# A change to a kernel

A Trainium2 kernel in Tile for eight cores. Each change is traced through the code before it is run; then its result is given, and at the end why.

## The inputs

From the reference program:

~~~python
D_MODEL = 2048
BATCH = 1
SEQ = 128
DEPTH = 1
DEC_BATCH = 1
DEC_SEQ = 512
PAST_LEN = 128
GRID_W = 64
N_HEADS = 8
QK_NOPE_DIM = 128
ROPE_DIM = 64
V_DIM = 128
KV_RANK = 256
ATTN_W = N_HEADS * V_DIM
CONV_W = D_MODEL - ATTN_W
CONV_K = 3
Q_COLS = N_HEADS * (QK_NOPE_DIM + ROPE_DIM)
IN_COLS = Q_COLS + KV_RANK + ROPE_DIM + 3 * CONV_W
D_FF = -(-8 * D_MODEL // (3 * 256)) * 256
Q_BLOCK = 128
ROPE_THETA = 10000.0
EPS = 1e-6
kernel_name = "hybrid_mla_shortconv_diffusion_step"
_drawn_inputs = setup_float32
def setup_float32(seed: int = 0) -> dict:
    key = jax.random.key(0)
    ks = jax.random.split(key, 24)
    f32 = jnp.float32
    def nrm(k, shape, s=1.0):
        return jax.random.normal(k, shape, f32) * s
    def gain(k, shape):
        return 1.0 + 0.05 * jax.random.normal(k, shape, f32)
    return {
        'x_prompt': nrm(ks[0], (BATCH, SEQ, D_MODEL)),
        'x_sample': nrm(ks[1], (DEC_BATCH, DEC_SEQ, D_MODEL)),
        'cache_ckv': nrm(ks[2], (DEC_BATCH, DEPTH, PAST_LEN, KV_RANK)),
        'cache_krope': nrm(ks[3], (DEC_BATCH, DEPTH, PAST_LEN, ROPE_DIM)),
        'c': nrm(ks[4], (DEC_BATCH, D_MODEL)),
        'c_ctx': nrm(ks[5], (D_MODEL,)),
        'w_ada': nrm(ks[6], (DEPTH, D_MODEL, 6 * D_MODEL), 0.5 * D_MODEL ** -0.5),
        'b_ada': nrm(ks[7], (DEPTH, 6 * D_MODEL), 0.02),
        'g_norm1': gain(ks[8], (DEPTH, D_MODEL)),
        'w_in': nrm(ks[9], (DEPTH, D_MODEL, IN_COLS), D_MODEL ** -0.5),
        'g_kv': gain(ks[10], (DEPTH, KV_RANK)),
        'w_uk': nrm(ks[11], (DEPTH, KV_RANK, N_HEADS, QK_NOPE_DIM), KV_RANK ** -0.5),
        'w_uv': nrm(ks[12], (DEPTH, KV_RANK, N_HEADS, V_DIM), KV_RANK ** -0.5),
        'w_conv': nrm(ks[13], (DEPTH, CONV_K, CONV_W), CONV_K ** -0.5),
        'g_attn_out': gain(ks[14], (DEPTH, ATTN_W)),
        'g_conv_out': gain(ks[15], (DEPTH, CONV_W)),
        'w_out': nrm(ks[16], (DEPTH, D_MODEL, D_MODEL), D_MODEL ** -0.5),
        'g_norm2': gain(ks[17], (DEPTH, D_MODEL)),
        'w_gate_up': nrm(ks[18], (DEPTH, D_MODEL, 2 * D_FF), D_MODEL ** -0.5),
        'w_down': nrm(ks[19], (DEPTH, D_FF, D_MODEL), D_FF ** -0.5),
        'g_final': gain(ks[20], (D_MODEL,)),
    }
def setup_float32(seed=0):
    import zlib
    import numpy as np
    out = dict(_drawn_inputs(seed))
    spreads = {}
    factors = {'cache_krope': 3.351, 'g_attn_out': 5.654, 'g_conv_out': 5.62, 'g_norm2': 4.099}
    for name, (base, spread) in spreads.items():
        noise = np.random.default_rng([zlib.crc32(name.encode()), seed]).standard_normal(out[name].shape)
        drawn = base * np.exp(spread * noise) if base else spread * noise
        out[name] = __import__('jax').numpy.asarray(drawn.astype(out[name].dtype))
    for name, factor in factors.items():
        out[name] = (out[name] * factor).astype(out[name].dtype)
    return out
def setup_inputs():
    return {k: jnp.asarray(v).astype(jnp.bfloat16) for k, v in setup_float32(0).items()}
~~~

## The kernel

This version passes the check below.

~~~python
import numpy as np
import ml_dtypes
from concourse import mybir
import concourse.bass as bass
BF = mybir.dt.bfloat16
F32 = mybir.dt.float32
AF = mybir.ActivationFunctionType
ALU = mybir.AluOpType
AX = mybir.AxisListType
EPS = 1e-6
ALL8 = ("core_a", "core_b", "hbm")
GROUPS = [list(range(8))]
SCALE = float((128 + 64) ** -0.5)
def input_shard_spec():
    return {
        "x_sample": (None, ALL8, None),
        "x_prompt": (None, ALL8, None),
        "g_norm1": (None, ALL8),
        "g_norm2": (None, ALL8),
        "g_attn_out": (None, ALL8),
        "g_conv_out": (None, ALL8),
        "w_conv": (None, None, ALL8),
        "w_uk": (None, None, ALL8, None),
        "w_uv": (None, None, ALL8, None),
        "w_out": (None, None, ALL8),
        "w_down": (None, ALL8, None),
    }
def _constants():
    bf = ml_dtypes.bfloat16
    ident = np.eye(128, dtype=np.float32)
    rot = np.zeros((128, 3, 64), np.float32)
    for d in range(32):
        rot[d + 32, 0, d] = -1.0
        rot[d, 0, d + 32] = 1.0
        rot[64 + d + 32, 1, d] = -1.0
        rot[64 + d, 1, d + 32] = 1.0
    for d in range(64):
        rot[64 + d, 2, d] = 1.0
    wide = np.zeros((128, 48), np.float32)
    for p in range(128):
        wide[p, 16 + p % 16] = 1.0
    selg = np.zeros((128, 2, 2, 128), np.float32)
    for r in range(8):
        for m in range(2):
            for g in range(2):
                selg[r * 4 + m * 2 + g, g, m, 16 * r:16 * r + 16] = 1.0
    cb = np.concatenate([ident, rot.reshape(128, 192), wide, selg.reshape(128, 512)], axis=1).astype(bf)
    rows = np.repeat(np.arange(8, dtype=np.float32), 64)
    cols = np.tile(np.arange(64, dtype=np.float32), 8)
    inv = (np.float32(10000.0) ** (-np.arange(16, dtype=np.float32) / np.float32(16))).astype(np.float32)
    ang = np.concatenate([rows[:, None] * inv, cols[:, None] * inv], axis=-1).astype(np.float32)
    cs, sn = np.cos(ang).T, np.sin(ang).T
    cf = np.zeros((128, 1024 + 128), np.float32)
    cf[0:64, 0:512] = np.concatenate([cs, cs], 0)
    cf[0:64, 512:1024] = np.concatenate([sn, sn], 0)
    p = np.arange(128)
    cf[:, 1024:] = (p[:, None] % 16 == p[None, :] % 16) / 2048.0
    return cb, cf
def kernel(tc, ins, outs):
    nc = tc.nc
    PE, ACT, DVE, PL, SP = nc.tensor, nc.scalar, nc.vector, nc.gpsimd, nc.sync
    cb_np, cf_np = _constants()
    cb_d = nc.inline_tensor(cb_np, name="cb_d")
    cf_d = nc.inline_tensor(cf_np, name="cf_d")
    def dep(inst, after):
        tc.add_manual_dep(inst.ins, after.ins.name,
                          mybir.DependencyInfo(mybir.DependencyClass.Sync, mybir.DependencyReason.DATA),
                          reason="pace")
    with tc.sbuf_pool(name="sb", bufs=1) as pool, \
         tc.psum_pool(name="psb", bufs=3) as psb, tc.psum_pool(name="pss", bufs=2) as pss, \
         tc.manual_schedule():
        top = [0]
        def at(name, shape, dt, off):
            return pool.tile(shape, dt, name=name, offset=off)
        def nbytes(shape, dt):
            n = 1
            for s in shape[1:]:
                n *= s
            n *= 4 if dt == F32 else 2
            return (n + 63) // 64 * 64
        class Region:
            def __init__(self, size):
                self.base = top[0]
                self.size = size
                top[0] += size
                self.cur = 0
            def reset(self):
                self.cur = 0
            def __call__(self, name, shape, dt):
                t = at(name, shape, dt, self.base + self.cur)
                self.cur += nbytes(shape, dt)
                assert self.cur <= self.size, (name, self.cur, self.size)
                return t
        def big():
            return psb.tile([128, 1024], F32, name="big")
        def small(shape, dt):
            return pss.tile(shape, dt, name="small")
        R1 = Region(47104)
        R1b = Region(32768)
        R2 = Region(46 * 1024)
        RM = Region(20480)
        RY = Region(20608)
        RP = Region(212800 - top[0])
        cb = RP("cb", [128, 880], BF)
        ident = cb[:, 0:128]
        rotm = cb[:, 128:320].rearrange("p (a d) -> p a d", a=3)
        wide = cb[:, 320:368]
        selg = cb[:, 368:880].rearrange("p (g m q) -> p g m q", g=2, m=2)
        ones_c = RP("ones_c", [128, 1], BF)
        ones_h = RP("ones_h", [8, 128], BF)
        ones_d = RP("ones_d", [8, 128], BF)
        mhalf = RP("mhalf", [128, 1], F32)
        eps_t = RP("eps_t", [128, 1], F32)
        vecT = RP("vecT", [128, 21], F32)
        xr = RP("xr", [128, 2, 8, 80], BF)
        sgc = RP("sgc", [128, 32], F32)
        cT = RP("cT", [128, 2, 16], BF)
        blk = RP("blk", [128, 2, 2, 2], F32)
        modg = RP("modg", [128, 8, 8], F32)
        modT = RP("modT", [128, 3, 2, 2], F32)
        g2c = RP("g2c", [128, 4], BF)
        g2row = RP("g2row", [4, 128], BF)
        g2all = RP("g2all", [32, 128], BF)
        G2 = RP("G2", [128, 2, 256], F32)
        gF = RP("gF", [128, 256], BF)
        gkv = RP("gkv", [80, 256], BF)
        st = RP("st", [128, 64], F32)
        wo = RP("wo", [128, 16, 256], BF)
        x2 = RP("x2", [128, 2, 640], F32)
        X2o = RP("X2o", [128, 5, 256], BF)
        Rn = RP("Rn", [128, 640], F32)
        rowc = RP("rowc", [1, 640], BF)
        rowa = RP("rowa", [1, 640], BF)
        rowy = RP("rowy", [1, 640], BF)
        rg_c = RP("rg_c", [8, 640], BF)
        rg_a = RP("rg_a", [8, 640], BF)
        rg_y = RP("rg_y", [8, 640], BF)
        crow = RP("crow", [32, 128], BF)
        cg = RP("cg", [128, 8, 2, 80], BF)
        yl0 = [RP("yl0A", [128, 384], BF), RP("yl0B", [128, 258], BF)]
        yl1 = RP("yl1", [128, 642], BF)
        sqt = RP("sqt", [128, 640], BF)
        bias = RP("bias", [128, 8], F32)
        ga2 = RP("ga2", [128, 2, 2], F32)
        cn_out = RP("cn_out", [128, 256], BF)
        kn_out = RP("kn_out", [128, 64], BF)
        ada1 = [R1(f"ada1_{a}", [128, 16, 256], BF) for a in range(2)]
        x_own = R1("x_own", [80, 2048], BF)
        xhat = R1("xhat", [80, 2048], BF)
        wckv = R1("wckv", [128, 16, 320], BF)
        wq = R1("wq", [128, 16, 256], BF)
        adaX = [ada1[0], ada1[1], at("ada_2", [128, 16, 256], BF, R1.base + 24576), at("ada_5", [128, 16, 256], BF, R1.base + 24576 + 10240)]
        ckT = at("ckT", [128, 2, 640], BF, R1.base + 16384 + 4096)
        hown = R1("hown", [128, 16, 80], BF)
        wcv = [R1b(f"wcv{i}", [128, 16, 128], BF) for i in range(3)]
        hg = [R1b(f"hg{i}", [128, 8, 4, 80], BF) for i in range(4)]
        TA = 384
        SEGA, SEGB = ((0, 384),), ((384, 512), (512, 640))
        mc = [RM("mcA", [128, 8, 384], BF), RM("mcB", [128, 8, 256], BF)]
        ma = [RM("maA", [128, 8, 384], BF), RM("maB", [128, 8, 256], BF)]
        yg0 = [RY("yg0A", [128, 8, 384], BF), RY("yg0B", [128, 8, 258], BF)]
        yg1 = RY("yg1", [128, 8, 642], BF)
        def tok(pair, r, lo, hi):
            return pair[0][:, r, lo:hi] if lo < TA else pair[1][:, r, lo - TA:hi - TA]
        rowsA = R2("rowsA", [14, 128], BF)
        rowsB = R2("rowsB", [7, 128], BF)
        ckc = R2("ckc", [128, 256], BF)
        krc = R2("krc", [128, 64], BF)
        wuk = R2("wuk", [128, 2, 128], BF)
        wuv = R2("wuv", [128, 2, 128], BF)
        ckcT = R2("ckcT", [128, 2, 128], BF)
        cn = R2("cn", [80, 256], BF)
        cnT = R2("cnT", [128, 2, 80], BF)
        qn = R2("qn", [128, 640], BF)
        qr = R2("qr", [64, 640], BF)
        tall = R2("tall", [128, 512], BF)
        kT = R2("kT", [128, 768], BF)
        krT = R2("krT", [64, 768], BF)
        krT_end = R2.cur
        V = R2("V", [128, 6, 128], BF)
        cos_f = R2("cos_f", [64, 1024], F32)
        cosT, sinT = cos_f[0:64, 0:512], cos_f[0:64, 512:1024]
        bsel = RP("bsel", [128, 128], F32)
        P = [R2(f"P{i}", [128, 640], BF) for i in range(5)]
        PT = R2("PT", [128, 5, 512], BF)
        PTp = R2("PTp", [128, 128], BF)
        xTo = R2("xTo", [128, 16, 80], BF)
        oa = [R2("oaA", [128, 384], BF), R2("oaB", [128, 256], BF)]
        cvr = R2("cvr", [128, 640], BF)
        cvs = [R2("cvsA", [128, 384], BF), R2("cvsB", [128, 256], BF)]
        ta = R2("ta", [64, 512], F32)
        tb = R2("tb", [64, 512], F32)
        us = R2("us", [128, 640], F32)
        zp = R2("zp", [128, 643], F32)
        yc = R2("yc", [128, 641], F32)
        pid = SP.partition_id()
        ACT.dma_start(out=x_own[0:64, :], in_=ins["x_sample"][0])
        ACT.dma_start(out=x_own[64:80, :], in_=ins["x_prompt"][0])
        ACT.dma_start(out=cb[:], in_=cb_d[:, :])
        PL.dma_start(out=crow[0:16, :], in_=ins["c_ctx"].rearrange("(k p) -> k p", p=128))
        PL.dma_start(out=crow[16:32, :], in_=ins["c"][0].rearrange("(k p) -> k p", p=128))
        ACT.preload_act_table_set("natural_log_exp_and_others")
        PL.memset(eps_t[:], EPS)
        PL.memset(mhalf[:], -0.5)
        PL.memset(ones_c[:], 1.0)
        PL.memset(ones_h[:], 1.0 / 1024)
        PL.memset(ones_d[:], 1.0 / 2048)
        PL.memset(zp[:, 0:1], 0.0)
        PL.memset(zp[:, 513:514], 0.0)
        PL.memset(zp[:, 642:643], 0.0)
        def ada_src(a, k0, k1):
            return ins["w_ada"][0, k0 * 128:k1 * 128, bass.ds(pid * 256 + a * 2048, 256)].rearrange("(k p) n -> p k n", p=128)
        GN1, BAD, GN2, GAT, GCV, WCV = 0, 2, 14, 16, 17, 18
        for a in (1, 0):
            for h in range(2):
                SP.dma_start(out=ada1[a][:, 8 * h:8 * h + 8, :], in_=ada_src(a, 8 * h, 8 * h + 8))
            if a == 1:
                SP.dma_start(out=rowsA[0:2, :], in_=ins["g_norm1"][0].rearrange("(m p) -> m p", p=128))
                b6 = ins["b_ada"][0].rearrange("(a q) -> a q", a=6)
                for m in range(2):
                    SP.dma_start(out=rowsA[2 + 6 * m:8 + 6 * m, :], in_=b6[:, bass.ds(pid * 256 + m * 128, 128)])
        def w_in_src(c0, n, dyn, k0=0, k1=16):
            c = bass.ds(pid * dyn + c0, n) if dyn else slice(c0, c0 + n)
            return ins["w_in"][0, k0 * 128:k1 * 128, c].rearrange("(k p) n -> p k n", p=128)
        def ld_wq(k0, k1):
            return SP.dma_start(out=wq[:, k0:k1, :], in_=w_in_src(0, 256, 192, k0, k1))
        ld_wq(0, 8)
        ld_wq(8, 12)
        def rsq(dst, src, tmp):
            n = src.shape[0]
            ACT.activation(tmp, src, AF.Ln, bias=eps_t[0:n, :])
            ACT.activation(dst, tmp, AF.Exp, scale=-0.5)
        def warm(n, cols=512):
            pw = small([128, 512], F32)
            for _ in range(n):
                PE.matmul(pw[:, 0:cols], lhsT=ident, rhs=cb[:, 0:cols], start=True, stop=True)
        ACT.activation(xhat[:], x_own[:], AF.Square, scale=float(2048 ** -0.5), accum_out=st[0:80, 0:1])
        rsq(st[0:80, 1:2], st[0:80, 0:1], st[0:80, 1:2])
        for h in range(2):
            px = small([128, 8, 80], BF)
            for k in range(8):
                PE.transpose(px[:, k, :], x_own[:, (8 * h + k) * 128:(8 * h + k + 1) * 128], ident[0:80, 0:80])
            DVE.tensor_copy(xTo[:, 8 * h:8 * h + 8, :], px[:])
        pt = small([128, 32], BF)
        PE.transpose(pt[:], crow[:], ident[0:32, 0:32])
        ACT.activation(sgc[:], pt[:], AF.Exp, scale=-1.0)
        DVE.tensor_scalar(xhat[:], x_own[:], st[0:80, 1:2], None, ALU.mult)
        DVE.tensor_scalar(sgc[:], sgc[:], 1.0, None, ALU.add)
        DVE.reciprocal(sgc[:], sgc[:])
        DVE.tensor_tensor(cT[:].rearrange("p g k -> p (g k)"), pt[:], sgc[:], ALU.mult)
        ACT.dma_start(out=rowsB[0:2, :], in_=ins["g_norm2"][0].rearrange("(m p) -> m p", p=128))
        ACT.dma_start(out=rowsB[2:3, :], in_=ins["g_attn_out"][:, :])
        ACT.dma_start(out=rowsB[3:4, :], in_=ins["g_conv_out"][:, :])
        ACT.dma_start(out=rowsB[4:7, :], in_=ins["w_conv"][0])
        pm = big()
        pmv = pm[:].rearrange("p (m x) -> p m x", m=2)
        def ada_mm(a, h):
            for m in range(2):
                for k in range(8 * h, 8 * h + 8):
                    PE.matmul(pmv[:, m, 2 * a:2 * a + 2], lhsT=ada1[a][:, k, m * 128:(m + 1) * 128], rhs=cT[:, :, k],
                              start=(k == 0), stop=(k == 15))
        for h in range(2):
            px = small([128, 8, 80], BF)
            for k in range(8):
                PE.transpose(px[:, k, :], xhat[:, (8 * h + k) * 128:(8 * h + k + 1) * 128], ident[0:80, 0:80])
            DVE.tensor_copy(hown[:, 8 * h:8 * h + 8, :], px[:])
        ada_mm(1, 0)
        ada_mm(1, 1)
        pt = small([128, 14], BF)
        PE.transpose(pt[:], rowsA[:], ident[0:14, 0:14])
        DVE.tensor_copy(vecT[:, 0:14], pt[:])
        ada_mm(0, 0)
        ada_mm(0, 1)
        warm(16)
        def bcol(a):
            return vecT[:, BAD:BAD + 12].rearrange("p (m a) -> p m a", m=2)[:, :, a].unsqueeze(2).broadcast_to([128, 2, 2])
        DVE.tensor_tensor(blk[:, :, 0, :], pmv[:, :, 2:4], bcol(1), ALU.add)
        DVE.scalar_tensor_tensor(blk[:, :, 0, :], blk[:, :, 0, :], 1.0,
                                 vecT[:, GN1:GN1 + 2].unsqueeze(2).broadcast_to([128, 2, 2]), ALU.add, ALU.mult)
        blk_done = DVE.tensor_tensor(blk[:, :, 1, :], pmv[:, :, 0:2], bcol(0), ALU.add)
        cc_cm = tc.collective(
            replica_groups=GROUPS, sems=20,
            shared_outs=[modg[:]] + [t[:] for t in hg] + [xr[:], cg[:], rg_c[:], rg_a[:], rg_y[:], g2all[:], X2o[:], yg1[:]]
            + [t[:] for t in mc + ma + yg0])
        cc = cc_cm.__enter__()
        sem = iter(cc.sems)
        def send(out, in_, **kw):
            s = next(sem)
            n = cc.remote_dma_broadcast_einops(out, in_, remote_sem=s, **kw)
            cc.wait_inc(s, n, acquire=[out])
        send(modg[:], blk[:].rearrange("p m a g -> p (m a g)"), repeat="R p x -> S p R x")
        mv = modg[:].rearrange("p r (m a g) -> p (r m) a g", m=2, a=2)
        mods = []
        for c in range(4):
            n = 4
            for g, lo, hi in ((1, 0, 64), (0, 64, 80)):
                k = 4 * c
                hv = hown[:, k:k + n, lo:hi]
                DVE.tensor_tensor(hv, hv, mv[:, k:k + n, 0, g].unsqueeze(2).broadcast_to([128, n, hi - lo]), ALU.mult)
                last = DVE.tensor_tensor(hv, hv, mv[:, k:k + n, 1, g].unsqueeze(2).broadcast_to([128, n, hi - lo]), ALU.add)
            mods.append(last)
            send(hg[c][:], hown[:, 4 * c:4 * c + 4, :], repeat="R p k t -> S p R k t")
        def ld_wckv(h, after):
            dep(SP.dma_start(out=wckv[:, 8 * h:8 * h + 8, :], in_=w_in_src(1536, 320, 0, 8 * h, 8 * h + 8)), after)
        ld_wckv(0, blk_done)
        dep(ld_wq(12, 16), mods[0])
        ld_wckv(1, mods[2])
        for h in range(2):
            PL.tensor_copy(wq[:, 8 * h:8 * h + 8, 192:256], wckv[:, 8 * h:8 * h + 8, 256:320])
        def ld_conv(i, after=None):
            for h in range(2):
                d = SP.dma_start(out=wcv[i][:, 8 * h:8 * h + 8, :], in_=w_in_src(1856 + 1024 * i, 128, 128, 8 * h, 8 * h + 8))
                if after is not None:
                    dep(d, after)
        ld_conv(2, mods[3])
        SP.dma_start(out=gkv[:], in_=ins["g_kv"][0:1, :].broadcast_to([80, 256]))
        SP.dma_start(out=cos_f[:], in_=cf_d[0:64, 0:1024])
        def hs(k, prompt):
            t = hg[k // 4]
            return t[:, :, k % 4, 64:80] if prompt else t[:, :, k % 4, 0:64]
        def step(ps, w, c0, k):
            PE.matmul(ps[:, 0:512], lhsT=w[:, k, c0:c0 + 128], rhs=hs(k, 0), start=(k == 0), stop=(k == 15))
            return PE.matmul(ps[:, 512:640], lhsT=w[:, k, c0:c0 + 128], rhs=hs(k, 1), start=(k == 0), stop=(k == 15))
        def part(ps, w, k0, k1, c0=0):
            for k in range(k0, k1):
                last = step(ps, w, c0, k)
            return last
        pq, pr = big(), big()
        pck = small([80, 256], F32)
        def ckv(k0, k1):
            for k in range(k0, k1):
                PE.matmul(pck[:], lhsT=hown[:, k, :], rhs=wckv[:, k, 0:256], start=(k == 0), stop=(k == 15))
        for c in range(3):
            part(pq, wq, 4 * c, 4 * c + 4)
            if c == 2:
                ckv(0, 8)
            part(pr, wq, 4 * c, 4 * c + 4, 128)
        part(pq, wq, 12, 16)
        pr_last = part(pr, wq, 12, 16, 128)
        pt = small([128, 7], BF)
        PE.transpose(pt[:], rowsB[:], ident[0:7, 0:7])
        DVE.tensor_copy(vecT[:, 14:21], pt[:])
        ACT.copy(qn[:], pq[:, 0:640])
        ACT.copy(tall[:], pr[:, 0:512])
        DVE.tensor_copy(qr[:, 512:640], pr[0:64, 512:640])
        DVE.tensor_copy(krT[:, 640:768], pr[64:128, 512:640])
        ld_conv(1, pr_last)
        SP.dma_start(out=ckc[:], in_=ins["cache_ckv"][0, 0])
        SP.dma_start(out=krc[:], in_=ins["cache_krope"][0, 0])
        SP.dma_start(out=wuk[:], in_=ins["w_uk"][0, :, 0, :].rearrange("(k p) n -> p k n", p=128))
        SP.dma_start(out=wuv[:], in_=ins["w_uv"][0, :, 0, :].rearrange("(k p) n -> p k n", p=128))
        ckv(8, 16)
        ACT.activation(cn[:], pck[:], AF.Square, scale=float(256 ** -0.5), accum_out=st[0:80, 2:3])
        rsq(st[0:80, 3:4], st[0:80, 2:3], st[0:80, 3:4])
        DVE.scalar_tensor_tensor(cn[:], pck[:], st[0:80, 3:4], gkv[:], ALU.mult, ALU.mult)
        pu = big()
        u_mid = part(pu, wcv[2], 0, 8)
        pcT = small([128, 2, 80], BF)
        for r in range(2):
            PE.transpose(pcT[:, r, :], cn[:, r * 128:(r + 1) * 128], ident[0:80, 0:80])
        cn_ev = DVE.tensor_copy(cnT[:], pcT[:])
        send(cg[:], cnT[:], repeat="R p k t -> S p R k t")
        send(xr[:], xTo[:], rearrange="R p (S k) t -> S p k R t")
        ld_conv(0, cn_ev)
        prot = small([64, 512], F32)
        PE.matmul(prot[:], lhsT=rotm[:, 0, :], rhs=tall[:], start=True, stop=True)
        DVE.tensor_tensor(ta[:], prot[:], sinT, ALU.mult)
        DVE.tensor_tensor(tb[:], tall[0:64, :], cosT, ALU.mult)
        DVE.tensor_tensor(qr[:, 0:512], ta[:], tb[:], ALU.add)
        part(pu, wcv[2], 8, 11)
        for r in range(2):
            DVE.tensor_copy(ckT[:, r, 0:512].rearrange("p (r t) -> p r t", r=8), cg[:, :, r, 0:64])
            DVE.tensor_copy(ckT[:, r, 512:640].rearrange("p (r t) -> p r t", r=8), cg[:, :, r, 64:80])
        pc = small([128, 3, 128], BF)
        for r in range(2):
            PE.transpose(pc[:, r, :], ckc[:, r * 128:(r + 1) * 128], ident)
        PE.transpose(pc[0:64, 2, :], krc[:], ident)
        DVE.tensor_copy(ckcT[:], pc[:, 0:2, :])
        DVE.tensor_copy(krT[:, 512:640], pc[0:64, 2, :])
        prot = small([128, 512], F32)
        PE.matmul(prot[:], lhsT=cb[:, 192:320], rhs=tall[:], start=True, stop=True)
        DVE.tensor_tensor(ta[:], prot[0:64, :], sinT, ALU.mult)
        DVE.tensor_tensor(tb[:], prot[64:128, :], cosT, ALU.mult)
        DVE.tensor_tensor(krT[:, 0:512], ta[:], tb[:], ALU.add)
        u_end = part(pu, wcv[2], 11, 16)
        ACT.copy(us[:], pu[:, 0:640])
        def ld_ada(a, buf, after):
            for h in range(2):
                dep(SP.dma_start(out=adaX[buf][:, 8 * h:8 * h + 8, :], in_=ada_src(a, 8 * h, 8 * h + 8)), after)
        ld_ada(2, 0, u_end)
        ld_ada(4, 1, u_end)
        def scores(i):
            s = big() if i < 4 else small([128, 512], F32)
            if i < 4:
                q0, segs = i * 128, ((0, 512), (512, 640))
            else:
                q0, segs = 512, ((640, 768),)
            o = segs[0][0]
            for a, b in segs:
                PE.matmul(s[:, a - o:b - o], lhsT=qn[:, q0:q0 + 128], rhs=kT[:, a:b], start=True, stop=False)
                PE.matmul(s[:, a - o:b - o], lhsT=qr[:, q0:q0 + 128], rhs=krT[:, a:b], start=False, stop=True)
            n = segs[-1][1] - o
            c = 8 + 4 * i
            DVE.reduce_max(st[:, c:c + 1], s[:, 0:n], axis=AX.X)
            DVE.tensor_scalar(st[:, c + 1:c + 2], st[:, c:c + 1], -SCALE, None, ALU.mult)
            ACT.activation(P[i][:, 0:n], s[:, 0:n], AF.Exp, bias=st[:, c + 1:c + 2], scale=SCALE, accum_out=st[:, c + 2:c + 3])
        def snorm(i):
            n, c = (640 if i < 4 else 128), 8 + 4 * i
            DVE.reciprocal(st[:, c + 3:c + 4], st[:, c + 2:c + 3])
            DVE.tensor_scalar(P[i][:, 0:n], P[i][:, 0:n], st[:, c + 3:c + 4], None, ALU.mult)
        def transp(i):
            if i < 4:
                pp = small([128, 5, 128], BF)
                for t in range(5):
                    PE.transpose(pp[:, t, :], P[i][:, t * 128:(t + 1) * 128], ident)
                ACT.copy(PT[:, :, i * 128:(i + 1) * 128], pp[:])
            else:
                pp = small([128, 128], BF)
                PE.transpose(pp[:], P[4][:, 0:128], ident)
                ACT.copy(PTp[:], pp[:])
        pk = big()
        for r in range(2):
            PE.matmul(pk[:, 0:512], lhsT=wuk[:, r, :], rhs=ckT[:, r, 0:512], start=(r == 0), stop=(r == 1))
        for r in range(2):
            PE.matmul(pk[:, 512:640], lhsT=wuk[:, r, :], rhs=ckcT[:, r, :], start=(r == 0), stop=(r == 1))
        for r in range(2):
            PE.matmul(pk[:, 640:768], lhsT=wuk[:, r, :], rhs=ckT[:, r, 512:640], start=(r == 0), stop=(r == 1))
        ACT.copy(kT[:], pk[:, 0:768])
        pcg = big()
        g_mid = part(pcg, wcv[1], 0, 4)
        pv = big()
        for i in range(6):
            for r in range(2):
                l = ckcT[:, r, :] if i == 4 else ckT[:, r, (0 if i < 4 else 512) + (i % 5) * 128:(0 if i < 4 else 512) + (i % 5) * 128 + 128]
                PE.matmul(pv[:, i * 128:(i + 1) * 128], lhsT=l, rhs=wuv[:, r, :], start=(r == 0), stop=(r == 1))
        ACT.copy(V[:].rearrange("p i d -> p (i d)"), pv[:, 0:768])
        scores(0)
        part(pcg, wcv[1], 4, 9)
        scores(1)
        snorm(0)
        g_end = part(pcg, wcv[1], 9, 16)
        transp(0)
        ld_ada(3, 2, g_mid)
        for h in range(2):
            dep(SP.dma_start(out=wo[:, 8 * h:8 * h + 8, :], in_=ins["w_out"][0, 1024 * h:1024 * h + 1024, :].rearrange("(k p) n -> p k n", p=128)), g_end)
        guG = at("guG", [128, 16, 256], BF, R1b.base + 4096)
        guU = at("guU", [128, 16, 256], BF, R1b.base + 12288)
        def gu_src(i, c0, n, k0, k1):
            return ins["w_gate_up"][0, k0 * 128:k1 * 128, bass.ds(pid * 704 + i * 5632 + c0, n)].rearrange("(k p) n -> p k n", p=128)
        for h in range(2):
            SP.dma_start(out=guG[:, 8 * h:8 * h + 8, :], in_=gu_src(0, 0, 256, 8 * h, 8 * h + 8))
        DVE.tensor_tensor(zp[:, 1:513], pcg[:, 0:512], us[:, 0:512], ALU.mult)
        DVE.tensor_tensor(zp[:, 514:642], pcg[:, 512:640], us[:, 512:640], ALU.mult)
        scores(2)
        snorm(1)
        ACT.activation(yc[:], zp[:, 0:641], AF.Copy, scale=vecT[:, WCV:WCV + 1])
        def rowsum(row, sqs):
            pw = small([1, 512], F32)
            pw2 = small([1, 128], F32)
            for i, q in enumerate(sqs):
                PE.matmul(pw[:], lhsT=ones_c[:], rhs=q[:, 0:512], start=(i == 0), stop=(i == len(sqs) - 1))
                PE.matmul(pw2[:], lhsT=ones_c[:], rhs=q[:, 512:640], start=(i == 0), stop=(i == len(sqs) - 1))
            ev = ACT.copy(row[:, 0:512], pw[:])
            DVE.tensor_copy(row[:, 512:640], pw2[:])
            return ev
        def ada_run(pm, n, buf):
            for m in range(2):
                for k in range(16):
                    PE.matmul(pm[:, m, n, :], lhsT=adaX[buf][:, k, m * 128:(m + 1) * 128], rhs=cT[:, :, k],
                              start=(k == 0), stop=(k == 15))
        def ada_fin(pm, n, a):
            return DVE.tensor_tensor(modT[:, n, :, :], pm[:, :, n, :], bcol(a), ALU.add)
        pbg = big()
        part(pbg, wcv[0], 0, 5)
        transp(1)
        snorm(2)
        DVE.scalar_tensor_tensor(yc[:], zp[:, 1:642], vecT[:, WCV + 1:WCV + 2], yc[:], ALU.mult, ALU.add)
        DVE.scalar_tensor_tensor(yc[:], zp[:, 2:643], vecT[:, WCV + 2:WCV + 3], yc[:], ALU.mult, ALU.add)
        part(pbg, wcv[0], 5, 10)
        transp(2)
        part(pbg, wcv[0], 10, 16)
        gcv = vecT[:, GCV:GCV + 1]
        DVE.tensor_tensor(cvr[:, 0:384], pbg[:, 0:384], yc[:, 0:384], ALU.mult)
        DVE.tensor_scalar(cvs[0][:], cvr[:, 0:384], gcv, None, ALU.mult)
        DVE.tensor_tensor(cvr[:, 384:512], pbg[:, 384:512], yc[:, 384:512], ALU.mult)
        DVE.tensor_tensor(cvr[:, 512:640], pbg[:, 512:640], yc[:, 513:641], ALU.mult)
        DVE.tensor_scalar(cvs[1][:], cvr[:, 384:640], gcv, None, ALU.mult)
        for i in range(2):
            send(mc[i][:], cvs[i][:], repeat="R p t -> S p R t")
        ACT.activation(sqt[:], cvr[:], AF.Square)
        scores(3)
        scores(4)
        po = big()
        def pv_mm(lo, hi):
            for t in range(5):
                PE.matmul(po[:, lo:hi], lhsT=V[:, t, :], rhs=PT[:, t, lo:hi], start=(t == 0), stop=(t == 4))
        gat = vecT[:, GAT:GAT + 1]
        pv_mm(0, 384)
        snorm(4)
        snorm(3)
        DVE.tensor_scalar(oa[0][:], po[:, 0:384], gat, None, ALU.mult)
        rowsum(rowc, [sqt])
        send(rg_c[:], rowc[:], repeat="R p t -> S (R p) t")
        send(ma[0][:], oa[0][:], repeat="R p t -> S p R t")
        pmb = big()
        pm = pmb[:, 0:12].rearrange("p (m n g) -> p m n g", m=2, n=3)
        ada_run(pm, 0, 0)
        transp(4)
        ada_run(pm, 1, 1)
        transp(3)
        ada_run(pm, 2, 2)
        for n, a in enumerate((2, 4, 3)):
            ada_fin(pm, n, a)
        warm(2)
        pv_mm(384, 512)
        PE.matmul(po[:, 512:640], lhsT=V[:, 5, :], rhs=PTp[:], start=True, stop=True)
        ACT.activation(cvr[:], po[:, 0:640], AF.Square)
        DVE.tensor_scalar(oa[1][:], po[:, 384:640], gat, None, ALU.mult)
        pc = small([128, 2, 128], BF)
        for r in range(2):
            PE.transpose(pc[:, r, :], ckT[:, r, 512:640], ident)
        DVE.tensor_copy(cn_out[:], pc[:].rearrange("p r n -> p (r n)"))
        pc = small([128, 64], BF)
        PE.transpose(pc[:], krT[:, 640:768], ident[0:64, 0:64])
        DVE.tensor_copy(kn_out[:], pc[:])
        R2.cur = krT_end
        Rb = R2("Rb", [128, 2, 640], F32)
        U = R2("U", [128, 2, 640], F32)
        Tc = R2("Tc", [128, 640], F32)
        Ty = R2("Ty", [128, 640], F32)
        v0 = R2("v0", [128, 640], F32)
        gs2 = R2("gs2", [128, 2, 2], F32)
        vv = R2("vv", [128, 640], F32)
        x2b = R2("x2b", [128, 2, 640], BF)
        X2t = R2("X2t", [128, 5, 256], BF)
        sqy = [R2(f"sqy{m}", [128, 640], BF) for m in range(2)]
        def rstd(dst, rg, ones):
            for lo, hi in ((0, 512), (512, 640)):
                pb = small([128, hi - lo], F32)
                PE.matmul(pb[:], lhsT=ones[:], rhs=rg[:, lo:hi], start=True, stop=True)
                ACT.activation(dst[:, lo:hi], pb[:], AF.Ln, bias=eps_t[:])
            ACT.activation(dst, dst, AF.Exp, scale=-0.5)
        def wout(ps, m, src, base, segs, r0=0, r1=8):
            for r in range(r0, r1):
                w = wo[:, base + r, m * 128:(m + 1) * 128]
                for lo, hi in segs:
                    PE.matmul(ps[:, lo:hi], lhsT=w, rhs=tok(src, r, lo, hi), start=(r == 0 and not (lo == 384 and len(segs) == 3)),
                              stop=(r == 7 and not (lo == 0 and len(segs) == 3)))
        groups = ((1, 0, 512), (0, 512, 640))
        def seg(ap, g):
            return ap.rearrange("p (r t) -> p r t", r=8)
        def conv_fin(m, pa):
            DVE.tensor_tensor(U[:, m, :], pa[:, 0:640], Rb[:, 1, :], ALU.mult)
        def xv(m, g):
            return xr[:, m, :, 0:64] if g else xr[:, m, :, 64:80]
        def x2_out(m):
            ACT.activation(sqy[m][:], x2[:, m, :], AF.Square)
            ACT.copy(x2b[:, m, :], x2[:, m, :])
        DVE.scalar_tensor_tensor(modT[:, 1, :, :], modT[:, 1, :, :], 1.0,
                                 vecT[:, GN2:GN2 + 2].unsqueeze(2).broadcast_to([128, 2, 2]), ALU.add, ALU.mult)
        DVE.tensor_tensor(gs2[:], modT[:, 0, :, :], modT[:, 1, :, :], ALU.mult)
        DVE.tensor_copy(yl0[1][:, 256:258], modT[:, 2, 0, :])
        DVE.tensor_copy(yl1[:, 640:642], modT[:, 2, 1, :])
        pa = big()
        wout(pa, 0, mc, 8, SEGA)
        rowa_ev = rowsum(rowa, [cvr])
        send(rg_a[:], rowa[:], repeat="R p t -> S (R p) t")
        send(ma[1][:], oa[1][:], repeat="R p t -> S p R t")
        wout(pa, 0, mc, 8, SEGB)
        rstd(Rb[:, 1, :], rg_c, ones_h)
        conv_fin(0, pa)
        for g, lo, hi in groups:
            DVE.scalar_tensor_tensor(seg(Tc[:, lo:hi], g), seg(U[:, 0, lo:hi], g), modT[:, 0, 0, g:g + 1], xv(0, g), ALU.mult, ALU.add)
        for g, lo, hi in groups:
            DVE.tensor_scalar(Ty[:, lo:hi], Tc[:, lo:hi], modT[:, 1, 0, g:g + 1], None, ALU.mult)
        pa1 = big()
        wout(pa1, 1, mc, 8, SEGA)
        rstd(Rb[:, 0, :], rg_a, ones_h)
        pa0 = big()
        wout(pa0, 0, ma, 0, SEGA)
        wout(pa0, 0, ma, 0, SEGB)
        wout(pa1, 1, mc, 8, SEGB)
        for b, segs in ((0, ((1, 0, 384),)), (1, ((1, 384, 512), (0, 512, 640)))):
            lo, hi = segs[0][1], segs[-1][2]
            DVE.tensor_tensor(v0[:, lo:hi], pa0[:, lo:hi], Rb[:, 0, lo:hi], ALU.mult)
            for g, a, e in segs:
                y0_ev = DVE.scalar_tensor_tensor(yl0[b][:, a - lo:e - lo], v0[:, a:e], gs2[:, 0, g:g + 1], Ty[:, a:e], ALU.mult, ALU.add)
            send(yg0[b][:], yl0[b][:], repeat="R p t -> S p R t")
        conv_fin(1, pa1)
        pa = big()
        wout(pa, 1, ma, 0, SEGA + SEGB)
        DVE.tensor_tensor(vv[:], pa[:, 0:640], Rb[:, 0, :], ALU.mult)
        DVE.tensor_tensor(vv[:], vv[:], U[:, 1, :], ALU.add)
        for g, lo, hi in groups:
            DVE.scalar_tensor_tensor(seg(x2[:, 1, lo:hi], g), seg(vv[:, lo:hi], g), modT[:, 0, 1, g:g + 1], xv(1, g), ALU.mult, ALU.add)
        for g, lo, hi in groups:
            y1_ev = DVE.tensor_scalar(yl1[:, lo:hi], x2[:, 1, lo:hi], modT[:, 1, 1, g:g + 1], None, ALU.mult)
        send(yg1[:], yl1[:], repeat="R p t -> S p R t")
        x2_out(1)
        for g, lo, hi in groups:
            DVE.scalar_tensor_tensor(x2[:, 0, lo:hi], v0[:, lo:hi], modT[:, 0, 0, g:g + 1], Tc[:, lo:hi], ALU.mult, ALU.add)
        x2_out(0)
        R1.reset()
        wd4 = at("wd4", [128, 2048], BF, R1b.base + 20480)
        R1b.cur = 24576
        wd5 = R1b("wd5", [128, 2, 512], BF)
        wd03 = R1("wd03", [128, 4, 2048], BF)
        guB = R1("guB", [128, 16, 960], BF)
        wd = [wd03[:, t, :] for t in range(4)] + [wd4[:]]
        dep(SP.dma_start(out=adaX[3][:, 0:8, :], in_=ada_src(5, 0, 8)), rowa_ev)
        for h in range(2):
            dep(SP.dma_start(out=guU[:, 8 * h:8 * h + 8, :], in_=gu_src(1, 0, 256, 8 * h, 8 * h + 8)), y0_ev)
        dep(SP.dma_start(out=adaX[3][:, 8:16, :], in_=ada_src(5, 8, 16)), y1_ev)
        SP.dma_start(out=bsel[:], in_=cf_d[:, 1024:1152])
        SP.dma_start(out=gF[:], in_=bass.AP(tensor=ins["g_final"], offset=0, ap=[[256, 8], [0, 16], [1, 256]]))
        SP.dma_start(out=outs[2][0, 0], in_=cn_out[:])
        SP.dma_start(out=outs[3][0, 0], in_=kn_out[:])
        def ld_guB(h, after):
            for i in range(2):
                dep(SP.dma_start(out=guB[:, 4 * h:4 * h + 4, 512 * i:512 * i + 448], in_=gu_src(i, 256, 448, 4 * h, 4 * h + 4)), after)
        RM.reset()
        act = RM("act", [128, 6, 640], BF)
        R2.cur = krT_end
        tg = [R2(f"tg{i}", [128, 640], F32) for i in range(2)]
        tu = [R2(f"tu{i}", [128, 640], F32) for i in range(2)]
        sg = [R2(f"sg{i}", [128, 640], BF) for i in range(2)]
        def gu_w(kind, k, i):
            if kind == 2:
                return guB[:, k, 384:512]
            if i < 2:
                return (guG, guU)[kind][:, k, i * 128:(i + 1) * 128]
            return guB[:, k, 512 * kind + (i - 2) * 128:512 * kind + (i - 1) * 128]
        YS = (((0, 384),), ((384, 512), (512, 642)))
        def ffn_mm(ps, kind, i, m, part=None):
            for b in (part,):
                for r in range(8):
                    k = 2 * r + m
                    w = gu_w(kind, k, i)
                    s, e = (m == 0 and r == 0), (m == 1 and r == 7)
                    if m == 1:
                        PE.matmul(ps[:, 0:512], lhsT=w, rhs=yg1[:, r, 0:512], start=s, stop=e)
                        last = PE.matmul(ps[:, 512:642], lhsT=w, rhs=yg1[:, r, 512:642], start=s, stop=e)
                    else:
                        for lo, hi in (YS[0] + YS[1] if b is None else YS[b]):
                            last = PE.matmul(ps[:, lo:hi], lhsT=w, rhs=tok(yg0, r, lo, hi), start=(s and lo != 384), stop=e)
            return last
        def ffn_out(i, pg, pu, n):
            b = i % 2
            u0 = 128 - n
            DVE.tensor_tensor(tg[b][0:n, :], pg[0:n, 0:640], Rn[0:n, :], ALU.mult)
            DVE.tensor_copy(bias[0:n, 4 * b:4 * b + 2], pg[0:n, 640:642])
            DVE.tensor_copy(bias[0:n, 4 * b + 2:4 * b + 4], pu[u0:128, 640:642])
            for g, lo, hi in groups:
                ACT.activation(sg[b][0:n, lo:hi], tg[b][0:n, lo:hi], AF.Silu, bias=bias[0:n, 4 * b + g:4 * b + g + 1])
            DVE.tensor_tensor(tu[b][0:n, :], pu[u0:128, 0:640], Rn[u0:128, :], ALU.mult)
            for g, lo, hi in groups:
                DVE.scalar_tensor_tensor(act[0:n, i, lo:hi], tu[b][0:n, lo:hi], bias[0:n, 4 * b + 2 + g:4 * b + 3 + g],
                                         sg[b][0:n, lo:hi], ALU.add, ALU.mult)
        pre = [big(), big(), big()]
        for b in range(2):
            ffn_mm(pre[0], 0, 0, 0, b)
            ffn_mm(pre[2], 0, 1, 0, b)
        ffn_mm(pre[1], 1, 0, 0)
        pms = small([128, 1, 2, 2], F32)
        ada_run(pms[:].rearrange("p n m g -> p m n g"), 0, 3)
        DVE.tensor_tensor(g2c[:].rearrange("p (m g) -> p m g", m=2), pms[:, 0, :, :], bcol(5), ALU.add)
        rowy_ev = rowsum(rowy, sqy)
        send(rg_y[:], rowy[:], repeat="R p t -> S (R p) t")
        for h in range(4):
            ld_guB(h, y1_ev if h == 0 else rowy_ev)
        PL.tensor_copy(guB[:, :, 448:512], guB[:, :, 896:960])
        ffn_mm(pre[0], 0, 0, 1)
        rstd(Rn[:], rg_y, ones_d)
        ACT.preload_act_table_set("silu_and_others")
        ffn_mm(pre[1], 1, 0, 1)
        ffn_out(0, pre[0], pre[1], 128)
        def x2o(j):
            px = small([128, 2, 128], BF)
            for m in range(2):
                PE.transpose(px[:, m, :], x2b[:, m, j * 128:(j + 1) * 128], ident)
            DVE.tensor_copy(X2t[:, j, :], px[:].rearrange("p m n -> p (m n)"))
        for i in range(1, 5):
            if i == 1:
                pgs = [pre[2], big()]
                ffn_mm(pgs[0], 0, 1, 1)
            else:
                pgs = [big(), big()]
                for m in range(2):
                    ffn_mm(pgs[0], 0, i, m)
            x2o(i - 1)
            if i == 4:
                x2o(4)
                send(X2o[:], X2t[:], rearrange="R (S t) j n -> S (R t) j n")
            for m in range(2):
                f_last = ffn_mm(pgs[1], 1, i, m)
            ffn_out(i, pgs[0], pgs[1], 128)
            if i == 1:
                for t in range(5):
                    dep(SP.dma_start(out=wd[t], in_=ins["w_down"][0, t * 128:(t + 1) * 128, :]), f_last)
                for n in range(2):
                    SP.dma_start(out=wd5[64 * n:64 * n + 64, :, :],
                                 in_=ins["w_down"][0, 640:704, :].rearrange("p (h n q) -> n p h q", h=2, n=2)[n])
            if i == 1:
                pt = small([4, 128], BF)
                PE.transpose(pt[:], g2c[:], ident)
                DVE.tensor_copy(g2row[:], pt[:])
                send(g2all[:], g2row[:], repeat="R p n -> S (R p) n")
            if i == 3:
                for g in range(2):
                    pg = small([128, 256], F32)
                    for m in range(2):
                        PE.matmul(pg[:, 128 * m:128 * m + 128], lhsT=selg[0:32, g, m, :], rhs=g2all[:], start=True, stop=True)
                    ACT.copy(G2[:, g, :], pg[:])
        p5 = big()
        for m in range(2):
            ffn_mm(p5, 2, 5, m)
        ffn_out(5, p5, p5, 64)
        DVE.tensor_copy(act[64:128, 5, :], act[0:64, 5, :])
        ACT.preload_act_table_set("natural_log_exp_and_others")
        cc_cm.__exit__(None, None, None)
        Gj = [at(f"Gj{j}", [128, 2048], BF, R1b.base + 4096 * j) for j in range(5)]
        Yj = [at(f"Yj{j}", [128, 8, 256], BF, R1.base + 16384 + 4096 * j) for j in range(5)]
        RY.reset()
        Sj = [RY(f"Sj{j}", [128, 2048], BF) for j in range(5)]
        zt = [at(f"zt{i}", [128, 256], F32, R2.base + i * 1024) for i in range(2)]
        zs = [at(f"zs{i}", [128, 256], F32, R2.base + 2048 + i * 1024) for i in range(2)]
        yo = [at(f"yo{i}", [128, 256], BF, R2.base + 4096 + i * 512) for i in range(2)]
        cc_cm = tc.collective(replica_groups=GROUPS, sems=16, shared_outs=[t[:] for t in Gj] + [t[:] for t in Yj])
        cc = cc_cm.__enter__()
        sem = iter(cc.sems)
        def down(j, h):
            pd = [big(), big()] if (j, h) == (4, 1) else [big()] * 2
            o = [0, 0] if (j, h) == (4, 1) else [0, 512]
            def pair(first):
                for n in range(2):
                    PE.matmul(pd[n][:, o[n]:o[n] + 512], lhsT=act[64 * n:64 * n + 64, 5, j * 128:(j + 1) * 128],
                              rhs=wd5[64 * n:64 * n + 64, h, :], start=first, stop=not first, tile_position=(64 * n, 0))
            if j > 0:
                pair(True)
            for n in range(2):
                for t in range(5):
                    c0 = h * 1024 + n * 512
                    PE.matmul(pd[n][:, o[n]:o[n] + 512], lhsT=act[:, t, j * 128:(j + 1) * 128], rhs=wd[t][:, c0:c0 + 512],
                              start=(t == 0 and j == 0), stop=(t == 4 and j > 0))
            if j == 0:
                pair(False)
            c0 = h * 1024
            S = Sj[j]
            if (j, h) == (4, 1):
                for n in range(2):
                    c = c0 + n * 512
                    ACT.copy(S[:, c:c + 512], pd[n][:, 0:512])
                    send(Gj[j][:, c:c + 512], S[:, c:c + 512], rearrange="R (S t) n -> S (R t) n")
            else:
                ACT.copy(S[:, c0:c0 + 512], pd[0][:, 0:512])
                DVE.tensor_copy(S[:, c0 + 512:c0 + 1024], pd[0][:, 512:1024])
                send(Gj[j][:, c0:c0 + 1024], S[:, c0:c0 + 1024], rearrange="R (S t) n -> S (R t) n")
        def fin_a(j):
            b = j % 2
            pz = small([128, 256], F32)
            for b in range(2):
                for q in range(4):
                    c = 2 * q + b
                    PE.matmul(pz[32 * q:32 * q + 32, :], lhsT=wide[:, 16 * (1 - b):16 * (1 - b) + 32], rhs=Gj[j][:, c * 256:(c + 1) * 256],
                              start=(b == 0), stop=(b == 1), tile_position=(0, 32 * q))
            b = j % 2
            g = 1 if j < 4 else 0
            DVE.tensor_tensor(zt[b][:], pz[:], G2[:, g, :], ALU.mult)
            DVE.tensor_tensor(zt[b][:], zt[b][:], X2o[:, j, :], ALU.add)
            ACT.activation(zs[b][:], zt[b][:], AF.Square, accum_out=st[:, 32 + j:33 + j])
        def fin_b(j):
            b = j % 2
            pq = small([128, 1], F32)
            PE.matmul(pq[:], lhsT=bsel[:], rhs=st[:, 32 + j:33 + j], start=True, stop=True)
            rsq(st[:, 48 + j:49 + j], pq[:], st[:, 40 + j:41 + j])
            DVE.scalar_tensor_tensor(yo[b][:], zt[b][:], st[:, 48 + j:49 + j], gF[:], ALU.mult, ALU.mult)
            send(Yj[j][:], yo[b][:], repeat="R (c t) n -> S (R t) c n", sizes={"c": 8})
            dst = outs[1][0, j * 128:(j + 1) * 128, :] if j < 4 else outs[0][0]
            SP.dma_start(out=dst, in_=Yj[j][:].rearrange("p c n -> p (c n)"))
        for j in range(5):
            down(j, 0)
            if j > 0:
                fin_a(j - 1)
            down(j, 1)
            if j > 0:
                fin_b(j - 1)
        fin_a(4)
        fin_b(4)
        cc_cm.__exit__(None, None, None)
~~~

## The check

Each version is built for the chip and then run in the instruction-level simulator with its race detector on. The run must end, and the outputs must be finite and agree with the reference within bounds. A version can fail by a data race, a semaphore race, a deadlock, NaN or inf, wrong values, a read of memory that it has not written, or a refusal by the build. The simulator fills memory that was never written with NaN and refuses most reads of bytes that still belong to an earlier tile. Tile gives a tile its slot at its first write; tiles of one tag take their slots in the order in which the code first writes them, while other ready work may be reordered; a deadlock over slots is found when the kernel is built.

## Change 1, to the kernel above

~~~diff
--- before.py
+++ after.py
@@ -454,14 +454,14 @@
         scores(2)
         snorm(1)
         ACT.activation(yc[:], zp[:, 0:641], AF.Copy, scale=vecT[:, WCV:WCV + 1])
-        def rowsum(row, sqs):
+        def rowsum(row, sqs, eng):
             pw = small([1, 512], F32)
             pw2 = small([1, 128], F32)
             for i, q in enumerate(sqs):
                 PE.matmul(pw[:], lhsT=ones_c[:], rhs=q[:, 0:512], start=(i == 0), stop=(i == len(sqs) - 1))
                 PE.matmul(pw2[:], lhsT=ones_c[:], rhs=q[:, 512:640], start=(i == 0), stop=(i == len(sqs) - 1))
             ev = ACT.copy(row[:, 0:512], pw[:])
-            DVE.tensor_copy(row[:, 512:640], pw2[:])
+            (eng.copy if eng is ACT else eng.tensor_copy)(row[:, 512:640], pw2[:])
             return ev
         def ada_run(pm, n, buf):
             for m in range(2):
@@ -482,13 +482,12 @@
         gcv = vecT[:, GCV:GCV + 1]
         DVE.tensor_tensor(cvr[:, 0:384], pbg[:, 0:384], yc[:, 0:384], ALU.mult)
         DVE.tensor_scalar(cvs[0][:], cvr[:, 0:384], gcv, None, ALU.mult)
+        send(mc[0][:], cvs[0][:], repeat="R p t -> S p R t")
+        scores(3)
         DVE.tensor_tensor(cvr[:, 384:512], pbg[:, 384:512], yc[:, 384:512], ALU.mult)
         DVE.tensor_tensor(cvr[:, 512:640], pbg[:, 512:640], yc[:, 513:641], ALU.mult)
         DVE.tensor_scalar(cvs[1][:], cvr[:, 384:640], gcv, None, ALU.mult)
-        for i in range(2):
-            send(mc[i][:], cvs[i][:], repeat="R p t -> S p R t")
-        ACT.activation(sqt[:], cvr[:], AF.Square)
-        scores(3)
+        send(mc[1][:], cvs[1][:], repeat="R p t -> S p R t")
         scores(4)
         po = big()
         def pv_mm(lo, hi):
@@ -496,24 +495,24 @@
                 PE.matmul(po[:, lo:hi], lhsT=V[:, t, :], rhs=PT[:, t, lo:hi], start=(t == 0), stop=(t == 4))
         gat = vecT[:, GAT:GAT + 1]
         pv_mm(0, 384)
+        ACT.activation(sqt[:], cvr[:], AF.Square)
+        snorm(3)
         snorm(4)
-        snorm(3)
         DVE.tensor_scalar(oa[0][:], po[:, 0:384], gat, None, ALU.mult)
-        rowsum(rowc, [sqt])
-        send(rg_c[:], rowc[:], repeat="R p t -> S (R p) t")
-        send(ma[0][:], oa[0][:], repeat="R p t -> S p R t")
         pmb = big()
         pm = pmb[:, 0:12].rearrange("p (m n g) -> p m n g", m=2, n=3)
         ada_run(pm, 0, 0)
-        transp(4)
         ada_run(pm, 1, 1)
         transp(3)
+        transp(4)
         ada_run(pm, 2, 2)
         for n, a in enumerate((2, 4, 3)):
             ada_fin(pm, n, a)
-        warm(2)
         pv_mm(384, 512)
         PE.matmul(po[:, 512:640], lhsT=V[:, 5, :], rhs=PTp[:], start=True, stop=True)
+        rowsum(rowc, [sqt], ACT)
+        send(rg_c[:], rowc[:], repeat="R p t -> S (R p) t")
+        send(ma[0][:], oa[0][:], repeat="R p t -> S p R t")
         ACT.activation(cvr[:], po[:, 0:640], AF.Square)
         DVE.tensor_scalar(oa[1][:], po[:, 384:640], gat, None, ALU.mult)
         pc = small([128, 2, 128], BF)
@@ -562,12 +561,13 @@
         DVE.tensor_copy(yl0[1][:, 256:258], modT[:, 2, 0, :])
         DVE.tensor_copy(yl1[:, 640:642], modT[:, 2, 1, :])
         pa = big()
-        wout(pa, 0, mc, 8, SEGA)
-        rowa_ev = rowsum(rowa, [cvr])
+        wout(pa, 0, mc, 8, SEGA, 0, 4)
+        rowa_ev = rowsum(rowa, [cvr], DVE)
         send(rg_a[:], rowa[:], repeat="R p t -> S (R p) t")
         send(ma[1][:], oa[1][:], repeat="R p t -> S p R t")
+        wout(pa, 0, mc, 8, SEGA, 4, 8)
+        rstd(Rb[:, 1, :], rg_c, ones_h)
         wout(pa, 0, mc, 8, SEGB)
-        rstd(Rb[:, 1, :], rg_c, ones_h)
         conv_fin(0, pa)
         for g, lo, hi in groups:
             DVE.scalar_tensor_tensor(seg(Tc[:, lo:hi], g), seg(U[:, 0, lo:hi], g), modT[:, 0, 0, g:g + 1], xv(0, g), ALU.mult, ALU.add)
@@ -589,6 +589,9 @@
         conv_fin(1, pa1)
         pa = big()
         wout(pa, 1, ma, 0, SEGA + SEGB)
+        pms = small([128, 1, 2, 2], F32)
+        ada_run(pms[:].rearrange("p n m g -> p m n g"), 0, 3)
+        DVE.tensor_tensor(g2c[:].rearrange("p (m g) -> p m g", m=2), pms[:, 0, :, :], bcol(5), ALU.add)
         DVE.tensor_tensor(vv[:], pa[:, 0:640], Rb[:, 0, :], ALU.mult)
         DVE.tensor_tensor(vv[:], vv[:], U[:, 1, :], ALU.add)
         for g, lo, hi in groups:
@@ -607,10 +610,10 @@
         wd03 = R1("wd03", [128, 4, 2048], BF)
         guB = R1("guB", [128, 16, 960], BF)
         wd = [wd03[:, t, :] for t in range(4)] + [wd4[:]]
-        dep(SP.dma_start(out=adaX[3][:, 0:8, :], in_=ada_src(5, 0, 8)), rowa_ev)
+        for h in range(2):
+            dep(SP.dma_start(out=adaX[3][:, 8 * h:8 * h + 8, :], in_=ada_src(5, 8 * h, 8 * h + 8)), rowa_ev)
         for h in range(2):
             dep(SP.dma_start(out=guU[:, 8 * h:8 * h + 8, :], in_=gu_src(1, 0, 256, 8 * h, 8 * h + 8)), y0_ev)
-        dep(SP.dma_start(out=adaX[3][:, 8:16, :], in_=ada_src(5, 8, 16)), y1_ev)
         SP.dma_start(out=bsel[:], in_=cf_d[:, 1024:1152])
         SP.dma_start(out=gF[:], in_=bass.AP(tensor=ins["g_final"], offset=0, ap=[[256, 8], [0, 16], [1, 256]]))
         SP.dma_start(out=outs[2][0, 0], in_=cn_out[:])
@@ -661,10 +664,7 @@
             ffn_mm(pre[0], 0, 0, 0, b)
             ffn_mm(pre[2], 0, 1, 0, b)
         ffn_mm(pre[1], 1, 0, 0)
-        pms = small([128, 1, 2, 2], F32)
-        ada_run(pms[:].rearrange("p n m g -> p m n g"), 0, 3)
-        DVE.tensor_tensor(g2c[:].rearrange("p (m g) -> p m g", m=2), pms[:, 0, :, :], bcol(5), ALU.add)
-        rowy_ev = rowsum(rowy, sqy)
+        rowy_ev = rowsum(rowy, sqy, DVE)
         send(rg_y[:], rowy[:], repeat="R p t -> S (R p) t")
         for h in range(4):
             ld_guB(h, y1_ev if h == 0 else rowy_ev)
~~~

### Trace

1. The diff, hunk by hunk.
- `rowsum` gains `eng`; the 128-column tail of `row` is copied from `pw2` by ACT or DVE.
- The conv block sends `mc[0]` earlier, places `scores(3)` between the `cvr` pieces, and sends `mc[1]` after them. It touches `pbg`, `cvr`, `cvs` and a `big` tile.
- `sqt` is squared after `pv_mm(0, 384)`; `snorm(3)` and `snorm(4)` swap, as do `transp(3)` and `transp(4)`; `warm(2)` goes; `rowsum(rowc, [sqt], ACT)` and the sends of `rg_c` and `ma[0]` move after the PV matmuls.
- `wout(pa, 0, mc, 8, SEGA)` splits into r 0–3 and 4–7 around the `rowa` sum; `rstd(Rb[:, 1, :], ...)` moves before SEGB.
- `pms`, `ada_run(..., 0, 3)` and the `g2c` write move up to just after the `wout(pa, 1, ma, ...)` call.
- Both halves of the `adaX[3]` load now depend on `rowa_ev`, at their old place in the text.
- The old `pms` block goes; `rowsum(rowy, sqy, DVE)` remains.

2. `rowsum` with ACT. Both copies read fp32 PSUM and write bf16 SBUF: `pw` [1,512] to `row[:, 0:512]`, `pw2` [1,128] to `row[:, 512:640]`. ScalarE may read PSUM, and `(eng.copy if eng is ACT else eng.tensor_copy)` picks a method used elsewhere on each engine. All three remaining calls pass an engine: `rowc` ACT, `rowa` DVE, `rowy` DVE. Legal.

3. Does `scores(3)` inside the conv block starve the `big` slots? There are three. `pbg` is live until the DVE product on `pbg[:, 512:640]`. `s2` is read by the `reduce_max` and Exp of `scores(2)`, both issued earlier, so besides `pbg` two slots become free without anything from this block. `scores(3)` takes one. Its `reduce_max` waits on PE matmuls that stand after all sixteen `wcv[0]` steps and need nothing from the later `pbg` reads. DVE then finishes `cvr`. `po` takes another slot. `scores(4)` uses `small`. No circular wait forms.

4. Is `cvs` sent whole? `cvs[0]` is written from `cvr[:, 0:384]` before `send(mc[0][:], ...)`, and `cvs[1]` from `cvr[:, 384:640]` before `send(mc[1][:], ...)`. `sqt` reads all 640 columns of `cvr` after the third piece. The later `ACT.activation(cvr[:], po[:, 0:640], AF.Square)` follows that read on ACT and is a tracked write after read. The number of sends is unchanged, and each takes `next(sem)` in the same code on every core.

5. Softmax order. `snorm(3)` uses columns 22–23 of `st`, `snorm(4)` columns 26–27; they are disjoint. `transp(3)` writes `PT[:, :, 384:512]` before `pv_mm(384, 512)` reads it, and `transp(4)` writes `PTp` before the `po[:, 512:640]` matmul. `warm(2)` produced only a scratch `small`, so removing it loses no data.

6. `rowc` after the PV matmuls: `sqt` is ready, and `rowsum` needs two `small` slots, whose earlier users (the two transposes) are evacuated by ACT copies issued earlier. `rg_c` is sent before `rstd(Rb[:, 1, :], rg_c, ones_h)`. The `ma[0]` send still precedes `wout(pa0, 0, ma, 0, SEGA)`.

7. Split SEGA. `wout` sets start with `r == 0` and stop with `r == 7`, so the calls 0–4 and 4–8 issue r = 0..3, then 4..7, with one start. The matmuls of `rowsum` in between write `small` banks, not `pa`. SEGB then starts at column 384 in the first bank of `pa`; by PSUM's rule this clears bits, not data, and SEGA is already complete. The sums stand.

8. Moved `ada_run`. It reads `adaX[buf][:, k, m * 128:(m + 1) * 128]` with `buf = 3`: first trip m=0, k=0; middle m=0, k=15; last m=1, k=15. `adaX[3]` is `at("ada_5", [128, 16, 256], BF, R1.base + 24576 + 10240)`. Who writes `ada_5` before this? The only writers are `SP.dma_start(out=adaX[3][:, 8 * h:8 * h + 8, :], in_=ada_src(5, ...))`, with h = 0 and 1. `ld_ada` is called only with buffers 0, 1 and 2. Those two DMAs stand after `x2_out(0)`, `R1.reset()` and the `guB` tile, which is later in the text than the new `ada_run` site.

9. Could the `rowa_ev` dependency put the load ahead? It makes the DMA wait for the `rowa` copy, which is an earlier bound only for the DMA. Nothing makes the 32 matmuls wait for the DMA. Dependencies are tracked as accesses are traced: at the matmuls, `ada_5` has no write in its history, and the later DMA becomes a write after read, ordered behind them. So the read sees the bytes before the load on every schedule.

10. What lies there? R1 offsets: the `ada1` pair is 16384, `x_own` to 20480, `xhat` to 24576, `wckv` (16·320·2 = 10240) to 34816, `wq` (8192) to 43008. `ada_5` begins at 34816, exactly `wq`'s 8192 bytes. Those bytes hold the q weights written under the name `wq`, whose last use was `part(pr, wq, 12, 16, 128)`. The tile `ada_5` gets its slot at its first write, which has not occurred, so the read is of bytes that still belong to an earlier tile. The check refuses such a read; were it let through, `g2c` would be finite but wrong and would spoil `G2`.

11. Remaining places. `pms` is a `small`, evacuated by the `g2c` add before later `small` users, and `bcol(5)` reads `vecT` filled long before. `g2c` is read by a transpose at i == 1, later. `y1_ev` still serves `ld_guB`. No cycle arises from the DMA waiting on the matmuls.

12. Weighing. One fault is certain: `ada_run(..., 0, 3)` reads `ada_5` before either of its loads exists in program order, over bytes of `wq`. It would be met as a read of another tile's data, ahead of any wrong value at the output. A refusal by the builder of a tile read before its slot exists would be the same fault reported earlier. The forecast is failure by such a read.

Verdict before the run: it reads memory that it has not written, or goes out of bounds (chance of passing: 3 in 100).

### Result

The version read memory that it had not written, or went out of bounds.

~~~text
concourse.bass_interp.WorkerFailure: Worker process crashed during simulation: 1 (exit code 1), 2 (exit code 1), 3 (exit code 1), 4 (exit code 1), 5 (exit code 1), 6 (exit code 1), 7 (exit code 1), 8 (exit code 1)
Worker 1 raised RuntimeError: Attempt to read data for sbuf tensor ada_5_152 (id: 52) accessed memory that's potentially conflicting with
- wq_150 (line 74, id: 50)
(The other workers' errors are in this exception's `raised`, and on stderr.)
~~~

## Trying a fix

Steps 8 to 10 found this fault. In the message, worker 1 reads `ada_5_152` (id 52) while its bytes are still those of `wq_150` (id 50); these are the 8192 bytes from R1 offset 34816. A repair must put both loads before `ada_run`, keeping the early run.

~~~diff
--- before.py
+++ after.py
@@ -590,4 +590,6 @@
         pa = big()
         wout(pa, 1, ma, 0, SEGA + SEGB)
+        for h in range(2):
+            dep(SP.dma_start(out=adaX[3][:, 8 * h:8 * h + 8, :], in_=ada_src(5, 8 * h, 8 * h + 8)), rowa_ev)
         pms = small([128, 1, 2, 2], F32)
         ada_run(pms[:].rearrange("p n m g -> p m n g"), 0, 3)
@@ -611,6 +613,4 @@
         guB = R1("guB", [128, 16, 960], BF)
         wd = [wd03[:, t, :] for t in range(4)] + [wd4[:]]
-        for h in range(2):
-            dep(SP.dma_start(out=adaX[3][:, 8 * h:8 * h + 8, :], in_=ada_src(5, 8 * h, 8 * h + 8)), rowa_ev)
         for h in range(2):
             dep(SP.dma_start(out=guU[:, 8 * h:8 * h + 8, :], in_=gu_src(1, 0, 256, 8 * h, 8 * h + 8)), y0_ev)
~~~

Both halves of `ada_5` are now written before the 32 matmuls read them, and the first write waits for the last use of `wq`. PE waits for the loads, which wait only for the earlier `rowa` copy, so no cycle arises. `guB`, which overlaps `ada_5`, is still written after the run. The remaining risk is a second fault among the reordered sends or PSUM slots; the slot order shows none. Chance of passing: 88 in 100.

The patched version passed the check.

The pass confirms that both `adaX[3]` loads now precede `ada_run`, with `rowa_ev` kept; it does not prove the other hunks singly, and the patched version was not run on a chip. The patch cures the fault and gives up no part of the change. The forecast's "which wait only for the earlier `rowa` copy" is false: as its first sentence says, the last use of `wq` holds them too.

## Why change 1 failed

The check refuses most reads of bytes that still belong to an earlier tile, this one among them, and a tile takes its bytes only at its first write in program order. Before the change both loads stood above `ada_run`, so Tile made the matmuls wait for them. A chip would be harmed too, by the code: the matmuls would multiply what `wq` left into `g2c`, hence `G2`, with the load ordered behind them (not run).

The trace in hindsight. The forecast was right, by the true cause; steps 8 to 10 decided it and hold. Step 10 is loose in one word: columns 192 to 255 of `wq` hold not q weights but the last 64 columns of `wckv`, put there by `PL.tensor_copy(wq[:, 8 * h:8 * h + 8, 192:256], ...)`; the fault is the same. Step 1's "at their old place in the text" holds only for the first half: the second stood below the two `guU` loads and Change 1 put it above them. The fault does not turn on this, since both places are below the new `ada_run`. The result settles step 12's doubt about where the refusal comes: in simulation, not in the build. The patched version passes with the other hunks of Change 1 kept, so the questions of steps 3 and 5 to 7, over slots, softmax order and the split SEGA, drew no complaint from this check.

To carry over. When a computation is moved up, find the writes of each operand it reads and confirm that those which supply the bytes it reads, here both halves, all stand earlier in program order; a `dep` on an early event does not move a load ahead of a read written above it.
